# A change to a kernel

A Trainium2 kernel in Tile. Each change is traced through the code before it is run; then its result is given, and at the end why.

## The inputs

From the reference program:

~~~python
D_MODEL = 1024
BATCH = 1
SEQ = 512
DEPTH = 1
DEC_BATCH = 8
DEC_SEQ = 8
PAST_LEN = 4096
PAGE_SIZE = 128
POOL_WINDOWS = (2, 4, 8, 16)
N_POOL_GROUPS = len(POOL_WINDOWS)
D_POOL = D_MODEL // 2
POOL_GROUP = D_POOL // N_POOL_GROUPS
POOL_BUF = max(POOL_WINDOWS) - 1
D_RNN = D_MODEL
N_RNN_BLOCKS = 8
RNN_BLOCK = D_RNN // N_RNN_BLOCKS
RNN_CONV = 4
RG_C = 8.0
N_HEADS = 4
HEAD_DIM = 128
D_Q = N_HEADS * HEAD_DIM
N_MEM = 256
D_MIX = D_POOL + D_RNN + D_Q
N_BRANCH = 3
D_FF = 3 * D_MODEL
FFN_CONV = 3
EPS = 1e-6
kernel_name = "hybrid_pool_rglru_memxattn_decoder_step"
~~~

The reference program's inputs, by name, type and shape:

~~~text
x_prompt: float32 [1, 512, 1024]
x_sample: float32 [8, 8, 1024]
mem_prompt: float32 [1, 256, 1024]
cache_mem_k: float32 [1, 8, 256, 4, 128]
cache_mem_v: float32 [1, 8, 256, 4, 128]
state_pool: float32 [1, 8, 15, 512]
state_rnn_conv: float32 [1, 8, 3, 1024]
state_rnn_h: float32 [1, 8, 1024]
state_ffn_conv: float32 [1, 8, 2, 3072]
g_mix: float32 [1, 1024]
w_in: float32 [1, 1024, 2048]
w_gate: float32 [1, 1024, 3072]
b_gate: float32 [1, 3072]
pool_w: float32 [1, 4, 128, 128]
pool_scale: float32 [1, 512]
rnn_conv_w: float32 [1, 4, 1024]
rnn_conv_b: float32 [1, 1024]
rnn_wa: float32 [1, 8, 128, 128]
rnn_ba: float32 [1, 1024]
rnn_wx: float32 [1, 8, 128, 128]
rnn_bx: float32 [1, 1024]
rnn_lambda: float32 [1, 1024]
g_mem: float32 [1, 1024]
w_k: float32 [1, 1024, 512]
w_v: float32 [1, 1024, 512]
w_br_pool: float32 [1, 512, 1024]
w_br_rnn: float32 [1, 1024, 1024]
w_br_attn: float32 [1, 512, 1024]
w_out: float32 [1, 1024, 1024]
g_ffn: float32 [1, 1024]
w_up: float32 [1, 1024, 6144]
ffn_conv_w: float32 [1, 3, 3072]
ffn_conv_b: float32 [1, 3072]
w_down: float32 [1, 3072, 1024]
g_final: float32 [1024]
~~~

## The kernel

This version passes the check below.

~~~python
from contextlib import ExitStack
import concourse.bass as bass
import concourse.tile as tile
from concourse import mybir
from concourse._compat import with_exitstack
from concourse.masks import make_identity
F32 = mybir.dt.float32
F32R = mybir.dt.float32r
AF = mybir.ActivationFunctionType
ALU = mybir.AluOpType
AX = mybir.AxisListType
PSUM = bass.MemoryType.PSUM
P = 128
NP_ = 512
NS = 64
T = NP_ + NS
TH = T // 2
KD = 8
NFF = 24
NH = 4
NB = 8
MEM = 256
EPS = 1e-6
UW = 612
RW = 600
PW = 720
PN = 711
NFB = 4
NGR = NFF // NFB
NPRE = 4
OPT = {"pool_add": "DDDD", "gx": "D", "ylo": "P", "ixc": "P", "hp": 100, "ahead": 2, "sq": 3, "madd": "P", "hpw": 100}
NUY, NUG, NUS, NUE = 16, 13, 1, 15
C_GMIX, C_GMEM, C_GFFN, C_GFIN = 0, 8, 16, 24
C_PSC = 32
C_RCW = 36
C_RCB = 68
C_BA, C_BX, C_LAM = 76, 84, 92
C_BG = 100
C_FCW = 124
C_FCB = 196
NPAR = 220
@with_exitstack
def tile_hybrid_decoder_step(ctx: ExitStack, tc: tile.TileContext, A: dict):
    nc = tc.nc
    cst = ctx.enter_context(tc.tile_pool(name="cst", bufs=1))
    sm = ctx.enter_context(tc.tile_pool(name="sm", bufs=2))
    ux = ctx.enter_context(tc.tile_pool(name="ux", bufs=4))
    wp = ctx.enter_context(tc.tile_pool(name="wp", bufs=3))
    mix = ExitStack()
    ua = mix.enter_context(tc.tile_pool(name="ua", bufs=1))
    ue = mix.enter_context(tc.tile_pool(name="ue", bufs=NUE))
    mc = mix.enter_context(tc.tile_pool(name="mc", bufs=1))
    psp = mix.enter_context(tc.tile_pool(name="psp", bufs=3, space=PSUM))
    right = {"side": "right", "reuse_waits": "tile"}
    phase = ExitStack()
    pp = phase.enter_context(tc.tile_pool(name="pp", bufs=2, **right))
    FF = {}
    uid, cur = [0], [""]
    def nm(p):
        uid[0] += 1
        return f"{p}{uid[0]}{cur[0]}"
    def unit_of(tag, bufs):
        def al(w=T, dt=F32):
            return ua.tile([P, T], dt, tag=tag, name=nm(tag), bufs=bufs)[:, :w]
        return al
    ty, tg, ts_ = unit_of("y", NUY), unit_of("g", NUG), unit_of("s", NUS)
    def xu(tag, shape, dt=F32R):
        return ux.tile([P] + shape, dt, tag=tag, name=nm(tag))
    def te(w=UW, dt=F32):
        if FF:
            return FF["v"].tile([P, T], dt, tag="v", name=nm("v"))[:, :w]
        return ue.tile([P, UW], dt, tag="e", name=nm("e"))[:, :w]
    def ps():
        return psp.tile([P, 2, 512], F32, tag="ps", name=nm("ps"))
    def eng(c):
        return nc.gpsimd if c == "P" else nc.vector
    def pq():
        if FF:
            return FF["d"].tile([P, 2, 512], F32, tag="d", name=nm("pd"))[:, 0, :]
        return psp.tile([P, 512], F32, tag="pq", name=nm("pq"), bufs=2)
    def f(ap):
        return ap.bitcast(F32)
    def v2(t):
        return t.rearrange("p (a b) -> p a b", a=2)
    def w2(ap):
        return ap if len(ap.shape) == 2 else ap.rearrange("p a b -> p (a b)")
    def sview(t, c0, sw, nb=NB):
        return t[:, c0 : c0 + nb * sw].rearrange("p (b c) -> p b c", b=nb)
    def split_to(hi, lo, src):
        nc.scalar.activation(hi, src, AF.Copy)
        nc.vector.tensor_tensor(lo, src, f(hi), ALU.subtract)
    def split(src, w=T, al=None):
        al = al or ty
        hi, lo = al(w, F32R), al(w, F32R)
        split_to(hi, lo, src)
        return hi, lo
    sched = make_schedule()
    seq = [k for op in sched for k in op_weights(op)]
    def weight_ap(k):
        n, i = k
        return w2(A[n][i])
    class Weights:
        ahead, dma_ahead = 2, 2
        def __init__(self):
            self.raw, self.hl, self.nr, self.ns, self.i = {}, {}, 0, 0, 0
        def load_to(self, i):
            while self.nr <= min(i, len(seq) - 1):
                ap = weight_ap(seq[self.nr])
                w = ap.shape[1]
                t = wp.tile([P, 1024], F32, tag="raw", name=nm("wr"), bufs=2)
                for c in self.parts(self.nr, w):
                    nc.sync.dma_start(t[:, c], ap[:, c])
                self.raw[self.nr] = t[:, :w]
                self.nr += 1
        @staticmethod
        def parts(i, w):
            return tuple(slice(c, c + 256) for c in range(0, 1024, 256)) if i == 0 else (slice(0, w),)
        def first(self):
            t = wp.tile([P, 1024], F32, tag="raw", name=nm("wr"), bufs=2)
            hi = wp.tile([P, 1024], F32R, tag="hi", name=nm("wh"))
            lo = wp.tile([P, 1024], F32R, tag="lo", name=nm("wl"))
            ap = weight_ap(seq[0])
            self.nr = self.ns = 1
            self.hl[0] = (hi, lo)
            for c in self.parts(0, 1024):
                nc.sync.dma_start(t[:, c], ap[:, c])
                split_to(hi[:, c], lo[:, c], t[:, c])
                yield
        def split_to(self, i):
            while self.ns <= min(i, len(seq) - 1):
                self.load_to(self.ns)
                r = self.raw.pop(self.ns)
                w = r.shape[1]
                hi = wp.tile([P, 1024], F32R, tag="hi", name=nm("wh"))[:, :w]
                lo = wp.tile([P, 1024], F32R, tag="lo", name=nm("wl"))[:, :w]
                for c in self.parts(self.ns, w):
                    split_to(hi[:, c], lo[:, c], r[:, c])
                self.hl[self.ns] = (hi, lo)
                self.ns += 1
        def get(self, key):
            i = self.i
            assert seq[i] == key, (seq[i], key)
            self.i += 1
            self.split_to(i)
            out = self.hl.pop(i)
            self.load_to(i + self.dma_ahead)
            if i < 2:
                self.split_to(i + 1)
            elif key[0] == "w_out":
                self.split_to(i + OPT["ahead"])
            else:
                with tc.high_priority(offset=OPT["hp"]):
                    self.split_to(i + OPT["ahead"])
            return out
    W = Weights()
    H288 = (slice(0, 288), slice(288, 576))
    HPS = (slice(0, 256), slice(256, 576))
    def mm3(out, w, xs, halves, first=True, last=True):
        wh, wl = w
        K = len(xs)
        for k in range(K):
            xh, xl = xs[k]
            ks = slice(k * P, (k + 1) * P)
            for i, (a, b) in enumerate(((wh, xh), (wh, xl), (wl, xh))):
                for c, hs in enumerate(halves):
                    nc.tensor.matmul(
                        out[:, c, : hs.stop - hs.start],
                        a[:, ks],
                        b[:, hs],
                        start=(first and k == 0 and i == 0),
                        stop=(last and k == K - 1 and i == 2),
                    )
    def wmm(key, xs, halves):
        w = W.get(key)
        p_ = ps()
        mm3(p_, w, xs, halves)
        return p_
    par = cst.tile([P, NPAR], F32, name="par")
    st_pool = mc.tile([P, 4, NB, 15], F32, name="st_pool")
    st_rnn = mc.tile([P, NB, NB, 3], F32, name="st_rnn")
    st_h = mc.tile([P, NB, NB], F32, name="st_h")
    st_ffn = cst.tile([P, NFF, NB, 2], F32, name="st_ffn")
    so_pool = mc.tile([P, 4, 9, 15], F32, name="so_pool")
    so_rnn = mc.tile([P, NB, 9, 3], F32, name="so_rnn")
    so_h = mc.tile([P, NB, 9], F32, name="so_h")
    so_ffn = cst.tile([P, NFF, 9, 2], F32, name="so_ffn")
    ident = cst.tile([P, P], F32, name="ident")
    ones = cst.tile([P, 1], F32, name="ones")
    dmy = cst.tile([P, 1], F32, name="dmy")
    lam = cst.tile([P, 8], F32, name="lam")
    icnt = cst.tile([P, 16], F32, name="icnt")
    def pc(c):
        return par[:, c : c + 1]
    def rstd_cols(sq, ntok):
        nt = (ntok + P - 1) // P
        p_ = pq()
        r = sm.tile([P, 8], F32, tag="rs", name=nm("rs"))
        v = sm.tile([P, 8], F32, tag="rv", name=nm("rv"))
        s = sm.tile([P, 8], F32, tag="rt", name=nm("rt"))
        nc.gpsimd.memset(v, 1.0)
        for t in range(nt):
            n = min(P, ntok - t * P)
            for i, q_ in enumerate(sq):
                nc.tensor.matmul(
                    p_[:n, t : t + 1], q_[:, t * P : t * P + n], ones, start=(i == 0), stop=(i == len(sq) - 1)
                )
        fl = ntok // P
        nc.vector.tensor_scalar(v[:, :fl], p_[:, :fl], 1.0 / 1024.0, EPS, ALU.mult, ALU.add)
        if nt > fl:
            n = ntok - fl * P
            nc.vector.tensor_scalar(v[:n, fl:nt], p_[:n, fl:nt], 1.0 / 1024.0, EPS, ALU.mult, ALU.add)
        nc.scalar.activation(s, v, AF.Sqrt)
        nc.vector.reciprocal(r, s)
        nc.vector.tensor_tensor(s, r, r, ALU.mult)
        nc.vector.scalar_tensor_tensor(s, s, -0.5, v, ALU.mult, ALU.mult)
        nc.vector.scalar_tensor_tensor(r, s, 1.5, r, ALU.add, ALU.mult)
        return r
    def rstd_bcast(r, ntok, al=None):
        nt = (ntok + P - 1) // P
        out = (al or ts_)(ntok)
        for g in range(0, nt, 4):
            p_ = pq()
            w = min(512, ntok - g * P)
            for t in range(g, min(g + 4, nt)):
                n = min(P, ntok - t * P)
                c = (t - g) * P
                nc.tensor.matmul(
                    p_[:, c : c + n], r[:n, t : t + 1].to_broadcast([n, P]), ident[:n, :n], start=True, stop=True
                )
            nc.scalar.activation(out[:, g * P : g * P + w], p_[:, :w], AF.Copy)
        return out
    class SqSum:
        def __init__(self, w):
            self.acc, self.w = None, w
        def add(self, x, eng=None):
            s = te(self.w)
            nc.scalar.activation(s, x, AF.Square)
            if self.acc is not None:
                (eng or nc.gpsimd).tensor_tensor(s, self.acc, s, ALU.add)
            self.acc = s
    def scaled_split_to(hi, lo, x, gcol):
        nc.scalar.activation(hi, x, AF.Identity, scale=pc(gcol))
        nc.vector.scalar_tensor_tensor(lo, x, pc(gcol), f(hi), ALU.mult, ALU.subtract)
    def scaled_evac(ext, p_, rbt, off, sw, so):
        nc.vector.tensor_tensor(
            v2(ext[:, off : off + NP_]), p_[:, :, :256], v2(rbt[:, :NP_]), ALU.mult
        )
        nc.vector.tensor_tensor(
            sview(ext, off + NP_, sw)[:, :, so:sw], sview(p_[:, 1], 256, 8), sview(rbt, NP_, 8), ALU.mult
        )
    S = {}
    def op_start():
        nc.sync.dma_start(par, A["par"])
        nc.gpsimd.memset(ones, 1.0)
        nc.scalar.activation(dmy, ones, AF.Sqrt)
        make_identity(nc, ident)
        xg, xs = [], []
        wf = W.first()
        for k in range(KD):
            next(wf, None)
            x = te(T)
            nc.sync.dma_start(x, A["xT"][:, k, :])
            xs.append(x)
            xt = xu(("xa", "xb")[k % 2], [2, T])
            hi, lo = xt[:, 0], xt[:, 1]
            scaled_split_to(hi, lo, x, C_GMIX + k)
            xg.append((hi, lo))
            if k == 4:
                W.load_to(1)
        for c in range(16):
            nc.gpsimd.memset(icnt[:, c : c + 1], 1.0 / (c + 1))
        S["xg"], S["xs"] = xg, xs
    def op_states():
        nc.sync.dma_start(st_rnn, A["st_rnn"])
        nc.sync.dma_start(st_pool, A["st_pool"])
    def op_rstd_x():
        nc.sync.dma_start(lam, A["par"][:, C_LAM : C_LAM + 8])
        nc.sync.dma_start(st_h, A["st_h"])
        nc.sync.dma_start(st_ffn, A["st_ffn"])
        sq = SqSum(T)
        for k in range(OPT["sq"], KD):
            sq.add(S["xs"][k], nc.vector)
        pa = None
        for k in range(OPT["sq"]):
            s = te(T)
            nc.gpsimd.tensor_tensor(s, S["xs"][k], S["xs"][k], ALU.mult)
            if pa is not None:
                nc.gpsimd.tensor_tensor(s, pa, s, ALU.add)
            pa = s
        nc.vector.tensor_tensor(sq.acc, sq.acc, pa, ALU.add)
        S["rb"] = rstd_bcast(rstd_cols((sq.acc,), T), T)
    sp8 = cst.tile([P, 8], F32, name="sp8")
    nsp8 = cst.tile([P, 8], F32, name="nsp8")
    def op_lambda():
        nlam, alam, ey, den, s2, pol = (sm.tile([P, 8], F32, tag=f"l{i}", name=f"lam{i}", bufs=1) for i in range(6))
        nc.vector.tensor_scalar(nlam, lam, -1.0, None, ALU.mult)
        nc.vector.tensor_tensor(alam, lam, nlam, ALU.max)
        nc.scalar.activation(ey, alam, AF.Exp, scale=-1.0)
        nc.vector.tensor_scalar(den, ey, 2.0, None, ALU.add)
        nc.vector.reciprocal(den, den)
        nc.vector.tensor_tensor(ey, ey, den, ALU.mult)
        nc.vector.tensor_tensor(s2, ey, ey, ALU.mult)
        nc.vector.memset(pol, 1.0 / 19.0)
        for d in (17, 15, 13, 11, 9, 7, 5, 3, 1):
            nc.vector.tensor_tensor(pol, pol, s2, ALU.mult)
            nc.vector.tensor_scalar(pol, pol, 1.0 / d, None, ALU.add)
        nc.vector.tensor_tensor(pol, pol, ey, ALU.mult)
        nc.vector.tensor_scalar(nlam, nlam, 0.0, None, ALU.max)
        nc.vector.scalar_tensor_tensor(pol, pol, 2.0, nlam, ALU.mult, ALU.add)
        nc.vector.tensor_scalar(sp8, pol, 8.0, None, ALU.mult)
        nc.vector.tensor_scalar(nsp8, pol, -8.0, None, ALU.mult)
    RH = (slice(0, 300), slice(300, 600))
    y_rnn = [None] * 8
    y_pool = [None] * 4
    wab = {}
    def load_wab(n):
        if n > 7:
            return
        r = pp.tile([P, 256], F32, tag="rab", name=nm("rab"), bufs=3)
        nc.sync.dma_start(r, A["wab"][n])
        with tc.high_priority(offset=OPT["hpw"]):
            hi = pp.tile([P, 256], F32R, tag="hab", name=nm("hab"), bufs=3)
            lo = pp.tile([P, 256], F32R, tag="lab", name=nm("lab"), bufs=3)
            split_to(hi, lo, r)
        wab[n] = (hi, lo)
    def op_pool_w():
        praw = te(512)
        nc.sync.dma_start(praw, w2(A["pool_w"]))
        S["pw"] = split(praw, 512, te)
    def op_rnn_mm(n):
        ext = te()
        nc.gpsimd.memset(ext[:, 0:3], 0.0)
        nc.gpsimd.tensor_copy(sview(ext, 515, 11)[:, :, 0:3], st_rnn[:, n])
        S["rp", n] = ext, wmm(("w_in", 4 + n), S["xg"], HPS)
    def op_rnn_conv(n):
        ext, p_ = S.pop(("rp", n))
        load_wab(n)
        scaled_evac(ext, p_, S["rb"], 3, 11, 3)
        nc.gpsimd.tensor_copy(so_rnn[:, n], sview(ext, 512, 11, 9)[:, :, 0:3])
        xc = te(RW)
        cw = C_RCW + 4 * n
        nc.vector.tensor_scalar(xc, ext[:, 0:RW], pc(cw), pc(C_RCB + n), ALU.mult, ALU.add)
        for j in range(1, 4):
            nc.vector.scalar_tensor_tensor(xc, ext[:, j : j + RW], pc(cw + j), xc, ALU.mult, ALU.add)
        S["xc", n] = xc
        S["xch", n] = split(xc, RW, te)
    def op_rnn_gate(n):
        xc, xs = S.pop(("xc", n)), [S.pop(("xch", n))]
        hi, lo = wab.pop(n)
        out = []
        for e, bc in enumerate((C_BA, C_BX)):
            es = slice(e * P, (e + 1) * P)
            t = te(RW)
            for hs in RH:
                p_ = pq()
                mm3(p_.unsqueeze(1), (hi[:, es], lo[:, es]), xs, (hs,))
                nc.scalar.activation(t[:, hs], p_[:, :300], AF.Sigmoid, bias=pc(bc + n))
            out.append(t)
        r, i = out
        eng(OPT["ixc"]).tensor_tensor(i, i, xc, ALU.mult)
        S["r", n], S["gx", n] = r, i
    def op_rnn_a(n):
        r = S.pop(("r", n))
        a, th = te(), te()
        nc.scalar.activation(a[:, :RW], r, AF.Exp, scale=nsp8[:, n : n + 1])
        nc.scalar.activation(th[:, :RW], r, AF.Tanh, scale=sp8[:, n : n + 1])
        nc.scalar.activation(r, a[:, :RW], AF.Square)
        nc.vector.scalar_tensor_tensor(th[:, :RW], r, 1.0, th[:, :RW], ALU.add, ALU.mult)
        S["a", n] = a, th
    def op_rnn_b(n):
        a, th = S.pop(("a", n))
        gx = S.pop(("gx", n))
        nc.scalar.activation(th[:, :RW], th[:, :RW], AF.Sqrt)
        eng(OPT["gx"]).tensor_tensor(gx, gx, th[:, :RW], ALU.mult)
        nc.gpsimd.memset(sview(a, 512, 11)[:, :, 2], 0.0)
        nc.gpsimd.tensor_copy(sview(gx, 512, 11)[:, :, 2], st_h[:, n])
        hs = th
        nc.vector.tensor_tensor_scan(hs[:, :RW], a[:, :RW], gx, 0.0, ALU.mult, ALU.add)
        nc.gpsimd.tensor_copy(so_h[:, n], sview(hs, 511, 11, 9)[:, :, 0])
        hi, lo = ty(T, F32R), ty(T, F32R)
        for o, i in ((lambda t: t[:, :NP_], hs[:, :NP_]), (lambda t: sview(t, NP_, 8), sview(hs, 512, 11)[:, :, 3:11])):
            nc.scalar.activation(o(hi), i, AF.Copy)
            eng(OPT["ylo"]).tensor_tensor(o(lo), i, f(o(hi)), ALU.subtract)
        y_rnn[n] = (hi, lo)
    def op_pool_mm(g):
        ext = pp.tile([P, PW], F32, tag="pe", name=nm("pext"), bufs=2)
        nc.gpsimd.memset(ext[:, 0:15], 0.0)
        nc.gpsimd.tensor_copy(sview(ext, 527, 23)[:, :, 0:15], st_pool[:, g])
        S["pp", g] = ext, wmm(("w_in", g), S["xg"], HPS)
    def op_pool_win(g):
        ext, p_ = S.pop(("pp", g))
        scaled_evac(ext, p_, S["rb"], 15, 23, 15)
        nc.gpsimd.tensor_copy(so_pool[:, g], sview(ext, 512, 23, 9)[:, :, 0:15])
        cur, sh, c0 = ext, 1, 0
        for _ in range(g + 1):
            nxt = pp.tile([P, PW], F32, tag="pw", name=nm("pw"), bufs=3)
            c0 += sh
            eng(OPT["pool_add"][g]).tensor_tensor(nxt[:, c0:PN], cur[:, c0:PN], cur[:, c0 - sh : PN - sh], ALU.add)
            cur, sh = nxt, sh * 2
        S["pc", g] = cur, ext
    def op_pool_d(g):
        cur, ext = S.pop(("pc", g))
        wnd = 2 << g
        d = pp.tile([P, PW], F32, tag="pw", name=nm("pd"), bufs=3)[:, :T]
        nc.vector.scalar_tensor_tensor(
            d[:, :NP_], cur[:, 15 : 15 + NP_], 1.0 / wnd, ext[:, 15 : 15 + NP_], ALU.mult, ALU.subtract
        )
        nc.vector.scalar_tensor_tensor(
            sview(d, NP_, 8), sview(cur, 527, 23)[:, :, 15:23], 1.0 / wnd,
            sview(ext, 527, 23)[:, :, 15:23], ALU.mult, ALU.subtract,
        )
        tmp = sm.tile([P, 16], F32, tag="pt", name=nm("pt"))
        nc.vector.tensor_tensor(tmp[:, : wnd - 1], cur[:, 15 : 15 + wnd - 1], icnt[:, : wnd - 1], ALU.mult)
        nc.vector.tensor_tensor(d[:, : wnd - 1], tmp[:, : wnd - 1], ext[:, 15 : 15 + wnd - 1], ALU.subtract)
        S["pd", g] = split(d, T, te)
    def op_pool_out(g):
        pwh, pwl = S["pw"]
        gs = slice(g * P, (g + 1) * P)
        hi, lo = ty(T, F32R), ty(T, F32R)
        xs = [S.pop(("pd", g))]
        for hs in H288:
            p2 = pq()
            mm3(p2.unsqueeze(1), (pwh[:, gs], pwl[:, gs]), xs, (hs,))
            scaled_split_to(hi[:, hs], lo[:, hs], p2[:, :TH], C_PSC + g)
        y_pool[g] = (hi, lo)
    merged = [None] * 8
    y_attn = []
    gates = {}
    def op_gate(b, m):
        p_ = wmm(("w_gate", 8 * b + m), S["xg"], H288)
        g = (tg if b < 2 else te if m < 4 else ty)(T)
        nc.vector.tensor_tensor(v2(g), p_[:, :, :TH], v2(S["rb"]), ALU.mult)
        nc.scalar.activation(g, g, AF.Sigmoid, bias=pc(C_BG + 8 * b + m))
        gates[b, m] = g
        if (b, m) == (2, 7):
            nc.scalar.activation(dmy, g[:, :1], AF.Sqrt)
    def op_branch(b, m):
        nm_, ys = (("br_pool", y_pool), ("br_rnn", y_rnn), ("br_attn", y_attn))[b]
        g = gates.pop((b, m))
        p_ = wmm((nm_, m), ys, H288)
        nc.vector.tensor_tensor(v2(g), p_[:, :, :TH], v2(g), ALU.mult)
        if b == 0:
            merged[m] = g
        else:
            eng("D" if b == 2 and m in (4, 6, 7) else OPT["madd"]).tensor_tensor(merged[m], merged[m], g, ALU.add)
    def op_mem():
        memg = []
        sqm = SqSum(512)
        for k2 in range(4):
            x = te(512)
            nc.sync.dma_start(x, w2(A["memT"][:, 2 * k2 : 2 * k2 + 2, :]))
            hi, lo = te(512, F32R), te(512, F32R)
            for e in range(2):
                s = slice(e * MEM, (e + 1) * MEM)
                scaled_split_to(hi[:, s], lo[:, s], x[:, s], C_GMEM + 2 * k2 + e)
                memg.append((hi[:, s], lo[:, s]))
            sqm.add(x)
        S["memg"] = memg
        S["sqm"] = sqm
    def op_rstd_m():
        sqm = S.pop("sqm")
        sq = te(MEM)
        nc.gpsimd.tensor_tensor(sq, sqm.acc[:, :MEM], sqm.acc[:, MEM:512], ALU.add)
        S["rm"] = rstd_cols((sq,), MEM)
        S["rmb"] = rstd_bcast(S["rm"], MEM, te)
    kT, vT = [None] * 2, [None] * 2
    def op_k_mm(hp):
        p_ = pq()
        for e in range(2):
            w = W.get(("w_k", 2 * hp + e))
            mm3(p_[:, e * MEM : (e + 1) * MEM].unsqueeze(1), w, S["memg"], (slice(0, MEM),))
        S["kp", hp] = p_
    def op_k(hp):
        p_ = S.pop(("kp", hp))
        ko = te(512)
        nc.vector.tensor_tensor(v2(ko), v2(p_), S["rmb"].unsqueeze(1).to_broadcast([P, 2, MEM]), ALU.mult)
        nc.gpsimd.dma_start(w2(A["o_k"][:, 2 * hp : 2 * hp + 2, :]), ko)
        kT[hp] = split(ko, 512)
    def op_v():
        vps = ps()
        for c in range(4):
            wh, wl = W.get(("w_v", c))
            for k2 in range(2):
                k = 2 * c + k2
                mh, ml = S["memg"][k]
                for mt in range(2):
                    ms = slice(mt * P, (mt + 1) * P)
                    ws = slice(k2 * 512, (k2 + 1) * 512)
                    for i, (a, b) in enumerate(((mh, wh), (mh, wl), (ml, wh))):
                        nc.tensor.matmul(
                            vps[:, mt, :], a[:, ms], b[:, ws], start=(k == 0 and i == 0), stop=(k == 7 and i == 2)
                        )
        for mt in range(2):
            vo = te(512)
            nc.vector.tensor_scalar(vo, vps[:, mt, :], S["rm"][:, mt : mt + 1], None, ALU.mult)
            nc.gpsimd.dma_start(A["o_v"][:, mt, :], vo)
            vT[mt] = split(vo, 512)
    SC = 128.0 ** -0.5
    def softmax(src, np_):
        mx = sm.tile([P, 2], F32, tag="mx", name=nm("mx"), bufs=4)
        ssum = sm.tile([P, 2], F32, tag="ssum", name=nm("ss"), bufs=4)
        nc.vector.tensor_reduce(mx[:np_], src, AX.X, ALU.max)
        nc.vector.tensor_scalar(mx[:np_], mx[:np_], -SC, None, ALU.mult)
        pt = te(512)
        for h in range(2):
            nc.scalar.activation(
                pt[:np_, h * MEM : (h + 1) * MEM], src[:, h, :], AF.Exp, scale=SC,
                bias=mx[:np_, h : h + 1], accum_out=ssum[:np_, h : h + 1],
            )
        nc.vector.reciprocal(ssum[:np_], ssum[:np_])
        for h in range(2):
            hs = slice(h * MEM, (h + 1) * MEM)
            nc.vector.tensor_scalar(pt[:np_, hs], pt[:np_, hs], ssum[:np_, h : h + 1], None, ALU.mult)
        return pt
    qs = [None] * 4
    qmask = [None] * 2
    def op_open_attn():
        phase.close()
        S["at"] = phase.enter_context(tc.tile_pool(name="at", bufs=2, **right))
        for g in range(2):
            qmask[g] = te()
            nc.gpsimd.memset(qmask[g], 0.0)
    def op_q(h):
        p_ = wmm(("w_in", 12 + h), S["xg"], HPS)
        qt = te(T)
        rb = S["rb"]
        nc.vector.tensor_tensor(v2(qt[:, :NP_]), p_[:, :, :256], v2(rb[:, :NP_]), ALU.mult)
        nc.vector.tensor_tensor(qt[:, NP_:], p_[:, 1, 256:320], rb[:, NP_:], ALU.mult)
        for g in range(2):
            nc.gpsimd.tensor_copy(sview(qmask[g], h * P, 40, 4)[:, :, 0:8], sview(qt, NP_ + 32 * g, 8, 4))
        qs[h] = split(qt[:, :NP_], NP_)
    def op_score(hp, i):
        ts_ = slice(i * P, (i + 1) * P)
        kh, kl = kT[hp]
        sp = v2(pq())
        for e in range(2):
            ks = slice(e * MEM, (e + 1) * MEM)
            qh, ql = qs[2 * hp + e]
            for j, (a, b) in enumerate(((qh, kh), (qh, kl), (ql, kh))):
                nc.tensor.matmul(sp[:, e, :MEM], a[:, ts_], b[:, ks], start=(j == 0), stop=(j == 2))
        S["pt", hp, i] = softmax(sp, P)
    def op_ptrans(hp, i):
        pt = S.pop(("pt", hp, i))
        half, s = i // 2, i % 2
        if s == 0:
            S["pth", hp, half] = [
                tuple(S["at"].tile([P, 512], F32R, tag="pth", name=nm("pth"), bufs=4) for _ in range(2)) for _ in range(2)
            ]
        tp = pq()
        for c in range(0, 512, P):
            nc.tensor.transpose(tp[:, c : c + P], pt[:, c : c + P], ident)
        for e in range(2):
            ph, pl = S["pth", hp, half][e]
            src = v2(tp[:, e * 256 : (e + 1) * 256])
            dh, dl = (v2(t)[:, :, s * P : (s + 1) * P] for t in (ph, pl))
            split_to(dh, dl, src)
    def op_pv(hp, half):
        if half == 0:
            al = ty if hp else tg
            for _ in range(2):
                y_attn.append((al(T, F32R), al(T, F32R)))
        op = ps()
        pt = S.pop(("pth", hp, half))
        hs = slice(half * 256, (half + 1) * 256)
        for e in range(2):
            hd = slice((2 * hp + e) * P, (2 * hp + e + 1) * P)
            ph, pl = pt[e]
            for mt in range(2):
                vh, vl = vT[mt]
                cs = slice(mt * 256, (mt + 1) * 256)
                for j, (a, b) in enumerate(((vh, ph), (vh, pl), (vl, ph))):
                    nc.tensor.matmul(
                        op[:, e, :256], a[:, hd], b[:, cs],
                        start=(mt == 0 and j == 0), stop=(mt == 1 and j == 2),
                    )
            oh, ol = y_attn[2 * hp + e]
            split_to(oh[:, hs], ol[:, hs], op[:, e, :256])
    def kv_load(nm_, b):
        t = S["at"].tile([P, 1024], F32, tag="kv", name=nm(nm_), bufs=4)
        nc.sync.dma_start(t, w2(A[nm_][b]))
        return t
    def op_sscore():
        sp = v2(pq())
        for b in range(NB):
            g, r = divmod(b, 4)
            kc = kv_load("ck", b)
            for e in range(NH):
                nc.tensor.matmul(
                    sp[32 * e : 32 * e + 32, g, :],
                    qmask[g][:, e * P + r * 32 : e * P + r * 32 + 32],
                    kc[:, e * MEM : (e + 1) * MEM],
                    start=(r == 0), stop=(r == 3),
                )
        S["spt"] = softmax(sp, P)
    def op_strans():
        pt = S.pop("spt")
        tp = pq()
        pm = []
        for c in range(4):
            t = te()
            nc.gpsimd.memset(t, 0.0)
            pm.append(t)
        for c in range(4):
            nc.tensor.transpose(tp[:, c * P : (c + 1) * P], pt[:, c * P : (c + 1) * P], ident)
        for c in range(4):
            for e in range(NH):
                dst = sview(pm[c], e * P, 40, 4)[:, :, 0:8]
                src = sview(tp, c * P + e * 32, 8, 4)
                if e % 2:
                    nc.scalar.activation(dst, src, AF.Copy)
                else:
                    nc.vector.tensor_copy(dst, src)
        S["pm"] = pm
    def op_spv():
        pm = S.pop("pm")
        op = pq()
        for b in range(NB):
            g, r = divmod(b, 4)
            vc = kv_load("cv", b)
            for mt in range(2):
                for e in range(NH):
                    nc.tensor.matmul(
                        op[32 * e : 32 * e + 32, g * P : (g + 1) * P],
                        pm[2 * g + mt][:, e * P + r * 32 : e * P + r * 32 + 32],
                        vc[:, mt * 512 + e * P : mt * 512 + (e + 1) * P],
                        start=(r == 0 and mt == 0), stop=(r == 3 and mt == 1),
                    )
        so = te(256)
        nc.vector.tensor_copy(so, op[:, :256])
        S["so"] = so
    def op_sout():
        so = S.pop("so")
        tp = pq()
        for g in range(2):
            nc.tensor.transpose(tp[:, g * P : (g + 1) * P], so[:, g * P : (g + 1) * P], ident)
        for e in range(NH):
            oh, ol = y_attn[e]
            src = v2(tp[:, :256])[:, :, e * 32 : (e + 1) * 32]
            split_to(v2(oh[:, NP_:]), v2(ol[:, NP_:]), src)
    h = [None] * 8
    def op_store_mix():
        nc.gpsimd.dma_start(A["o_pool"], so_pool)
        nc.gpsimd.dma_start(A["o_rnn"], so_rnn)
        nc.gpsimd.dma_start(A["o_h"], so_h)
    def op_load_h(m):
        if m == 0:
            phase.close()
            S["fp"] = phase.enter_context(tc.tile_pool(name="fp", bufs=1, **right))
            S["h"] = S["fp"].tile([P, KD, T], F32, tag="h", name="h")
        h[m] = S["h"][:, m, :]
        nc.sync.dma_start(h[m], A["xT"][:, m, :])
    mgh = {}
    def op_msplit(m):
        for c, tag in enumerate(("xa", "xb")):
            if (c, m // 2) not in mgh:
                mgh[c, m // 2] = xu(tag, [2, 2, TH])
            t = mgh[c, m // 2][:, m % 2]
            split_to(t[:, 0], t[:, 1], merged[m][:, H288[c]])
    def op_ffn():
        mix.close()
        ff = ExitStack()
        def pool(name, bufs, space=None):
            kw = {} if space is None else {"space": space}
            return ff.enter_context(tc.tile_pool(name=name, bufs=bufs, reuse_waits="tile", **kw))
        fb, fr, fs, fu = pool("fb", 1), pool("fr", 2), pool("fs", 3), pool("fu", 6)
        fv = pool("fv", 5)
        pb, pd = pool("pb", 4, PSUM), pool("pd", 2, PSUM)
        hrs = ExitStack()
        hr = hrs.enter_context(tc.tile_pool(name="hr", bufs=1, reuse_waits="tile"))
        FF.update(v=fv, d=pd)
        S["h3"] = S["h"]
        def bank():
            return pb.tile([P, 512], F32, tag="b", name=nm("pb"))
        def tu():
            return fu.tile([P, TH], F32, tag="u", name=nm("u"))
        def bt(i, w=1152):
            return fb.tile([P, 1152], F32R, tag=f"b{i}", name=nm(f"b{i}_"))[:, :w]
        def raw():
            return wp.tile([P, 1024], F32, tag="raw", name=nm("wr"), bufs=2)
        def ring():
            return (
                wp.tile([P, 1024], F32R, tag="hi", name=nm("wh")),
                wp.tile([P, 1024], F32R, tag="lo", name=nm("wl")),
            )
        def single():
            return (
                fs.tile([P, 512], F32R, tag="sh", name=nm("sh")),
                fs.tile([P, 512], F32R, tag="sl", name=nm("sl")),
            )
        def k4(ap):
            return ap.rearrange("p (k t) -> p k t", k=4)
        wo = {}
        def wo_load(m):
            r = raw()
            nc.sync.dma_start(r, weight_ap(("w_out", m)))
            wo[m] = bt(2 * m - 6, 1024), bt(2 * m - 5, 1024)
            split_to(*wo[m], r)
        hw = [[None, None], [None, None]]
        sqs = {}
        def out_mm(c, m, ks_=range(8), p_=None):
            p_ = bank() if p_ is None else p_
            wh, wl = wo[m]
            for k in ks_:
                x = mgh[c, k // 2][:, k % 2]
                ks = slice(k * P, (k + 1) * P)
                for i, (a, b) in enumerate(((wh, 0), (wh, 1), (wl, 0))):
                    nc.tensor.matmul(
                        p_[:, :TH], a[:, ks], x[:, b], start=(k == 0 and i == 0), stop=(k == 7 and i == 2)
                    )
            return p_
        def out_post(c, m, p_):
            hs = h[m][:, H288[c]]
            nc.vector.tensor_tensor(hs, p_[:, :TH], hs, ALU.add)
            s = tu()
            nc.scalar.activation(s, hs, AF.Square)
            if m == 0:
                sqs[c] = [s]
            elif m < 7:
                nc.gpsimd.tensor_tensor(s, sqs[c][0], s, ALU.add)
                sqs[c] = [s]
            else:
                sqs[c].append(s)
            nc.scalar.activation(hw[c][m // 4][:, m % 4, :], hs, AF.Identity, scale=pc(C_GFFN + m))
        def bcast(r):
            p_ = pq()
            for t in range(3):
                n = min(P, TH - t * P)
                nc.tensor.matmul(
                    p_[:, t * P : t * P + n], r[:n, t : t + 1].to_broadcast([n, P]), ident[:n, :n],
                    start=True, stop=True,
                )
            return p_[:, :TH].unsqueeze(1).to_broadcast([P, 4, TH])
        def norm(c, i, rl):
            nc.vector.tensor_tensor(hw[c][i], hw[c][i], rl, ALU.mult)
        B = {}
        def form(name, i, src):
            hi, lo = k4(bt(2 * i)), k4(bt(2 * i + 1))
            split_to(hi, lo, src)
            B[name] = hi, lo
        wu = A["w_up"]
        R, SR, DR, WA, WS, W1, WD = {}, {}, {}, {}, {}, {}, {}
        def load_R(j):
            R[j] = fr.tile([P, 1536], F32, tag="R", name=nm("R"))
            nc.sync.dma_start(R[j][:, 512:], w2(wu[j][:, 2:4]))
            nc.sync.dma_start(R[j][:, :512], wu[j][:, 0])
        def load_S(j):
            SR[j] = raw() if j > 2 else xu("xb" if j else "xa", [1152], F32)[:, :1024]
            nc.sync.dma_start(SR[j], w2(wu[j][:, 0:2]))
            nc.gpsimd.dma_start(SR[j], w2(wu[j][:, 1:3]), accum_op=ALU.add)
        def load_D(g, q):
            DR[g, q] = raw()
            nc.sync.dma_start(DR[g, q], A["w_down"][g, q])
        def load_A(j):
            R["A", j] = raw()
            nc.sync.dma_start(R["A", j], w2(wu[j][:, 2:4]))
        def prep_A(j):
            WA[j] = ring()
            r = R.pop(("A", j)) if ("A", j) in R else R[j][:, 512:]
            split_to(*WA[j], r)
        def prep_S2(j):
            r = R[j]
            nc.vector.tensor_tensor(r[:, 512:1024], r[:, 512:1024], SR[j][:, :512], ALU.add)
            W1[j, 6] = single()
            split_to(*W1[j, 6], r[:, 512:1024])
        def prep_S(j):
            WS[j] = ring()
            split_to(*WS[j], SR[j])
        def prep_22(j):
            W1[j, 4] = single()
            split_to(*W1[j, 4], R[j][:, :512])
        def prep_S4(j):
            r = R[j]
            nc.vector.tensor_tensor(r[:, 1024:], r[:, 1024:], r[:, 512:1024], ALU.add)
            W1[j, 3] = single()
            split_to(*W1[j, 3], r[:, 1024:])
        def prep_D(g, q):
            WD[g, q] = ring()
            split_to(*WD[g, q], DR.pop((g, q)))
        def prod(p_, w, c0, x, first=True):
            wh, wl = w
            xh, xl = B[x]
            for k in range(4):
                ks = slice(c0 + k * P, c0 + (k + 1) * P)
                for i, (a, b) in enumerate(((wh, xh), (wh, xl), (wl, xh))):
                    nc.tensor.matmul(
                        p_[:, :TH], a[:, ks], b[:, k, :],
                        start=(first and k == 0 and i == 0), stop=(k == 3 and i == 2),
                        skip_group_check=not first,
                    )
        C = {}
        def P1(j):
            C["b1", j] = bank()
            prod(C["b1", j], WA[j], 0, "B11")
            C["u", j] = tu()
            nc.scalar.activation(C["u", j], C["b1", j][:, :TH], AF.Copy)
        def P2(j):
            p_ = C.pop(("b1", j))
            prod(p_, WA.pop(j), 512, "B21", first=False)
            C["v", j] = te(T)
            nc.scalar.activation(C["v", j][:, :TH], p_[:, :TH], AF.Copy)
        def P6(j):
            p_ = bank()
            prod(p_, W1.pop((j, 6)), 0, "T2")
            u = C["u", j]
            nc.vector.tensor_tensor(u, p_[:, :TH], u, ALU.subtract)
        def P7(j):
            C["b7", j] = p_ = bank()
            prod(p_, WS[j], 512, "T3")
            C["u3", j] = tu()
            nc.vector.tensor_tensor(C["u3", j], p_[:, :TH], C["u", j], ALU.add)
        def P5(j):
            C["b5", j] = p_ = bank()
            prod(p_, WS.pop(j), 0, "T1")
            u3 = C.pop(("u3", j))
            C["x", j] = ext = FF["x"].tile([P, UW], F32, tag="x", name=nm("ext"))
            nc.gpsimd.memset(ext[:, 0:2], 0.0)
            nc.gpsimd.tensor_copy(sview(ext, 514, 10)[:, :, 0:2], st_ffn[:, j])
            n = NP_ - TH
            nc.vector.tensor_tensor(ext[:, 2 + TH : 2 + NP_], u3[:, :n], p_[:, :n], ALU.subtract)
            nc.vector.tensor_tensor(
                sview(ext, 514, 10)[:, :, 2:10], sview(u3, n, 8), sview(p_, n, 8), ALU.subtract
            )
        def P4(j):
            p_ = C.pop(("b7", j))
            prod(p_, W1.pop((j, 4)), 0, "T4", first=False)
            ext = C["x", j]
            nc.vector.tensor_tensor(ext[:, 2 : 2 + TH], p_[:, :TH], C["u", j], ALU.add)
        def conv(j):
            ext = C["x", j]
            nc.gpsimd.tensor_copy(so_ffn[:, j], sview(ext, 512, 10, 9)[:, :, 0:2])
            gc = FF["x"].tile([P, UW], F32, tag="x", name=nm("gc"))
            cw = C_FCW + 3 * j
            nc.scalar.activation(gc[:, :592], ext[:, 0:592], AF.Identity, scale=pc(cw), bias=pc(C_FCB + j))
            for q_ in range(1, 3):
                nc.vector.scalar_tensor_tensor(
                    gc[:, :592], ext[:, q_ : q_ + 592], pc(cw + q_), gc[:, :592], ALU.mult, ALU.add
                )
            nc.scalar.activation(ext[:, :NP_], gc[:, :NP_], AF.Gelu_apprx_tanh)
            nc.scalar.activation(sview(ext, NP_, 8), sview(gc, 512, 10)[:, :, 2:10], AF.Gelu_apprx_tanh)
        def P3(j):
            p_ = C.pop(("b5", j))
            prod(p_, W1.pop((j, 3)), 0, "B22", first=False)
            nc.vector.tensor_tensor(C["v", j][:, TH:], p_[:, :TH], C.pop(("u", j)), ALU.subtract)
        prods = {}
        def post(j):
            v, ext = C.pop(("v", j)), C.pop(("x", j))
            nc.gpsimd.tensor_tensor(v, v, ext[:, :T], ALU.mult)
            t = xu(("xa", "xb")[j % 2], [2, T])
            prods[j] = t[:, 0], t[:, 1]
            split_to(t[:, 0], t[:, 1], v)
        def down(g, m):
            wh, wl = WD[g, m // 2]
            p_ = pd.tile([P, 2, 512], F32, tag="d", name=nm("pd"))
            for k in range(NFB):
                xh, xl = prods[g * NFB + k]
                ks = slice((m % 2) * 512 + k * P, (m % 2) * 512 + (k + 1) * P)
                for i, (a, b) in enumerate(((wh, xh), (wh, xl), (wl, xh))):
                    for c, hs in enumerate(H288):
                        nc.tensor.matmul(
                            p_[:, c, :TH], a[:, ks], b[:, hs],
                            start=(k == 0 and i == 0), stop=(k == NFB - 1 and i == 2),
                        )
            nc.vector.tensor_tensor(v2(h[m]), p_[:, :, :TH], v2(h[m]), ALU.add)
        wo[0], wo[1], wo[2] = (W.get(("w_out", m)) for m in range(3))
        hw[0] = [hr.tile([P, 4, TH], F32, tag=f"r{i}", name=nm("hr")) for i in range(2)]
        for m in range(8):
            if m + 3 < 8:
                wo_load(m + 3)
            if m == 0:
                first2 = [out_mm(0, i, range(7)) for i in range(2)]
            out_post(0, m, out_mm(0, m, (7,), first2[m]) if m < 2 else out_mm(0, m))
        hw[1] = [xu("xa", [4, TH], F32) for i in range(2)]
        xt2 = xu("xa", [4, TH], F32)
        load_S(0)
        for m in range(8):
            out_post(1, m, out_mm(1, m))
            if m == 0:
                r1 = rstd_cols(sqs[0], TH)
                load_R(0)
            if m == 2:
                rl1 = bcast(r1)
                norm(0, 0, rl1)
                norm(0, 1, rl1)
                form("B11", 5, hw[0][0])
                form("B21", 6, hw[0][1])
                load_R(1)
                load_A(2)
                load_A(3)
            if m == 3:
                prep_A(0)
            if m == 5:
                prep_A(1)
            if m == 6:
                prep_A(2)
                prep_S2(0)
            if m == 7:
                prep_22(0)
                prep_S4(0)
        P1(0)
        load_S(1)
        load_S(2)
        r2 = rstd_cols(sqs[1], TH)
        P1(1)
        prep_A(3)
        rl2 = bcast(r2)
        norm(1, 0, rl2)
        norm(1, 1, rl2)
        P2(0)
        x11, x21 = hw[0]
        x12, x22 = hw[1]
        nc.vector.tensor_tensor(x11, x11, x12, ALU.subtract)
        nc.vector.tensor_tensor(xt2, x22, x11, ALU.add)
        form("T2", 0, xt2)
        P2(1)
        prep_S(0)
        load_S(3)
        load_R(2)
        P1(2)
        nc.vector.tensor_tensor(x12, x12, x22, ALU.subtract)
        P1(3)
        form("T3", 1, x12)
        P2(2)
        P2(3)
        def first_steps(k):
            if k == 0:
                form("T1", 2, x11)
            elif k == 1:
                nc.vector.tensor_tensor(x21, x21, xt2, ALU.subtract)
                form("T4", 3, x21)
                hrs.close()
                FF["x"] = pool("fx", 4)
            elif k == 2:
                form("B22", 4, x22)
        for j in range(NFF):
            pre = j < NPRE
            g, q = j // NFB - 1, j % NFB
            n = j + 1
            more = n < NFF
            npre = n < NPRE
            late = 0 < j <= NPRE
            if not pre:
                P1(j)
                if more:
                    prep_A(n)
            P6(j)
            if j == 0:
                first_steps(0)
            if more and pre and not npre:
                prep_A(n)
            if more:
                prep_S2(n)
            if not pre:
                P2(j)
            P7(j)
            if j == 0:
                first_steps(1)
            if more:
                prep_S(n)
                if 3 < n + 1 < NFF:
                    load_S(n + 1)
            P5(j)
            if j == 0:
                first_steps(2)
            if late:
                conv(j - 1)
            P4(j)
            if not pre:
                conv(j)
            if more:
                prep_22(n)
            if late:
                post(j - 1)
            P3(j)
            if more:
                prep_S4(n)
                if n + 2 < NFF:
                    load_R(n + 2)
            if not pre:
                post(j)
                down(g, 2 * q)
            if more and not npre:
                load_D(n // NFB - 1, n % NFB)
                prep_D(n // NFB - 1, n % NFB)
            if not pre:
                down(g, 2 * q + 1)
        nc.gpsimd.dma_start(A["o_ffn"], so_ffn)
        last = NGR - 1
        for q in range(4):
            r = raw()
            nc.sync.dma_start(r, A["w_down"][last, q])
            WD[last, q] = bt(2 * q, 1024), bt(2 * q + 1, 1024)
            split_to(*WD[last, q], r)
        FC = (slice(0, 320), slice(320, 576))
        def last_mm(c, m):
            cs = FC[c]
            n = cs.stop - cs.start
            wh, wl = WD[last, m // 2]
            p_ = bank()
            for k in range(NFB):
                xh, xl = prods[last * NFB + k]
                ks = slice((m % 2) * 512 + k * P, (m % 2) * 512 + (k + 1) * P)
                for i, (a, b) in enumerate(((wh, xh), (wh, xl), (wl, xh))):
                    nc.tensor.matmul(
                        p_[:, :n], a[:, ks], b[:, cs],
                        start=(k == 0 and i == 0), stop=(k == NFB - 1 and i == 2),
                    )
            hc = h[m][:, cs]
            nc.vector.tensor_tensor(hc, p_[:, :n], hc, ALU.add)
            if m == 0:
                S["sqf", c] = SqSum(n)
            if m < 7:
                S["sqf", c].add(hc)
            else:
                s7 = te(n)
                nc.scalar.activation(s7, hc, AF.Square)
                S["sq7", c] = s7
            nc.scalar.activation(hc, hc, AF.Identity, scale=pc(C_GFIN + m))
        def fin_cols(c):
            cs = FC[c]
            S["fr", c] = rstd_cols((S["sqf", c].acc, S["sq7", c]), cs.stop - cs.start)
        def final(c):
            cs = FC[c]
            n = cs.stop - cs.start
            r = S["fr", c]
            rl = pq()
            for t in range((n + P - 1) // P):
                w = min(P, n - t * P)
                nc.tensor.matmul(
                    rl[:, t * P : t * P + w], r[:w, t : t + 1].to_broadcast([w, P]), ident[:w, :w],
                    start=True, stop=True,
                )
            for q_ in range(4):
                ms = slice(2 * q_, 2 * q_ + 2)
                hc = S["h"][:, ms, cs]
                nc.vector.tensor_tensor(hc, hc, rl[:, :n].unsqueeze(1).to_broadcast([P, 2, n]), ALU.mult)
                (nc.sync, nc.scalar)[q_ % 2].dma_start(A["yT"][:, ms, cs], hc)
        for m in range(8):
            last_mm(0, m)
        for m in range(7):
            last_mm(1, m)
            if m == 1:
                fin_cols(0)
            if m == 3:
                final(0)
        last_mm(1, 7)
        fin_cols(1)
        final(1)
        ff.close()
    L = locals()
    for op in sched:
        cur[0] = "_" + "_".join(str(x) for x in op if not isinstance(x, tuple))
        L["op_" + op[0]](*op[1:])
    phase.close()
def op_weights(op):
    k, a = op[0], op[1:]
    if k == "rnn_mm":
        return [("w_in", 4 + a[0])]
    if k == "pool_mm":
        return [("w_in", a[0])]
    if k == "gate":
        return [("w_gate", 8 * a[0] + a[1])]
    if k == "branch":
        return [(("br_pool", "br_rnn", "br_attn")[a[0]], a[1])]
    if k == "k_mm":
        return [("w_k", 2 * a[0]), ("w_k", 2 * a[0] + 1)]
    if k == "v":
        return [("w_v", c) for c in range(4)]
    if k == "q":
        return [("w_in", 12 + a[0])]
    if k == "ffn":
        return [("w_out", m) for m in range(3)]
    return []
OPS = {
    "a": "start", "j": "states", "x": "rstd_x", "W": "pool_w", "L": "lambda",
    "r": "rnn_mm", "c": "rnn_conv", "R": "rnn_gate", "A": "rnn_a", "B": "rnn_b",
    "p": "pool_mm", "w": "pool_win", "d": "pool_d", "o": "pool_out", "g": "gate", "b": "branch",
    "m": "mem", "K": "k_mm", "M": "rstd_m", "k": "k", "V": "v", "N": "open_attn", "Q": "q", "S": "score",
    "T": "ptrans", "P": "pv", "s": "sscore", "t": "strans", "v": "spv", "z": "sout",
    "h": "load_h", "H": "msplit", "Y": "store_mix", "X": "ffn",
}
MIX = """
    a x j r0 c0 g01 p3 r1 W R0 g00 p2 c1 L R1 w3 w2 d3 r2 A0 A1 p1 r3 w1 c2 B1 o3 g02 R2 B0 d2 p0 c3 d1 w0 g03
    A2 o1 R3 r4 d0 r5 o2 A3 B3 g04 o0 g05 B2 c4 b02 b01 c5 g06 R5 b03 A5 g07 B5 b00 R4 A4 r6 B4 c6 g10 b07 b05
    r7 b06 R6 A6 c7 g11 R7 A7 g12 g16 B6 b04 B7 g13 g14 b10 g15 b11 b12 g17 b13 m b14 K0 b15 b17 N M Q0 k0 Q1 K1
    k1 b16 S01 S00 Q2 T00 V S02 T01 Q3 S03 P00 s T02 T03 S10 S11 S12 T10 g20 t T11 P01 g21 S13 T12 v P10 g23 T13
    g22 P11 z g24 b20 h0 g25 b21 g26 H0 h1 H1 b22 h2 Y h3 b25 b26 b23 g27 H3 b24 b27 H2 H6 h4 H5 h5 h6 H4 h7 H7
    X
"""
def make_schedule():
    return [(OPS[t[0]],) + tuple(int(c) for c in t[1:]) for t in MIX.split()]
_OUTS = {
    "yT": (P, KD, T),
    "o_pool": (P, 4, 9, 15),
    "o_rnn": (P, NB, 9, 3),
    "o_h": (P, NB, 9),
    "o_ffn": (P, NFF, 9, 2),
    "o_k": (P, NH, MEM),
    "o_v": (P, 2, 512),
}
def kernel(**inputs):
    import numpy as np
    import concourse.bacc as _bacc
    import concourse.tile as _tile
    from concourse import mybir as _mybir
    from concourse.bass_utils import run_bass_kernel_spmd as _run
    I = {k: np.asarray(v) for k, v in inputs.items()}
    C = np.ascontiguousarray
    def feat(a):
        n = a.shape[-1] // P
        return np.moveaxis(a.reshape(a.shape[:-1] + (n, P)), -1, 0)
    def mtiles(w):
        k, m = w.shape
        return C(w.reshape(k // P, P, m // P, P).transpose(2, 1, 0, 3))
    def up_blocks(w):
        b = w.reshape(2, 4, P, 2, NFF, P).transpose(4, 2, 3, 0, 1, 5)
        return C(np.stack([b[:, :, 0, 1], b[:, :, 0, 0], b[:, :, 1, 0], b[:, :, 1, 1]], 2).reshape(NFF, P, 4, 512))
    xall = np.concatenate([I["x_prompt"].reshape(NP_, 1024), I["x_sample"].reshape(NS, 1024)], 0)
    arr = {
        "xT": C(xall.reshape(T, KD, P).transpose(2, 1, 0)),
        "memT": C(I["mem_prompt"].reshape(MEM, KD, P).transpose(2, 1, 0)),
        "w_in": mtiles(I["w_in"][0]),
        "w_gate": mtiles(I["w_gate"][0]),
        "w_k": mtiles(I["w_k"][0]),
        "w_v": C(I["w_v"][0].reshape(4, 2, P, 512).transpose(0, 2, 1, 3)),
        "br_pool": mtiles(I["w_br_pool"][0]),
        "br_rnn": mtiles(I["w_br_rnn"][0]),
        "br_attn": mtiles(I["w_br_attn"][0]),
        "w_out": mtiles(I["w_out"][0]),
        "w_up": up_blocks(I["w_up"][0]),
        "w_down": C(I["w_down"][0].reshape(NGR, NFB, P, 4, 2, P).transpose(0, 3, 2, 4, 1, 5).reshape(NGR, 4, P, 1024)),
        "wab": C(np.concatenate([I["rnn_wa"][0], I["rnn_wx"][0]], axis=2)),
        "pool_w": C(I["pool_w"][0].transpose(1, 0, 2)),
    }
    par = [
        feat(I["g_mix"][0]), feat(I["g_mem"][0]), feat(I["g_ffn"][0]), feat(I["g_final"]),
        feat(I["pool_scale"][0]),
        feat(I["rnn_conv_w"][0]).transpose(0, 2, 1).reshape(P, 32),
        feat(I["rnn_conv_b"][0]), feat(I["rnn_ba"][0]), feat(I["rnn_bx"][0]), feat(I["rnn_lambda"][0]),
        feat(I["b_gate"][0]),
        feat(I["ffn_conv_w"][0]).transpose(0, 2, 1).reshape(P, 72),
        feat(I["ffn_conv_b"][0]),
    ]
    arr["par"] = C(np.concatenate(par, axis=1))
    arr["st_pool"] = C(feat(I["state_pool"][0]).transpose(0, 3, 1, 2))
    arr["st_rnn"] = C(feat(I["state_rnn_conv"][0]).transpose(0, 3, 1, 2))
    arr["st_h"] = C(feat(I["state_rnn_h"][0]).transpose(0, 2, 1))
    arr["st_ffn"] = C(feat(I["state_ffn_conv"][0]).transpose(0, 3, 1, 2))
    arr["ck"] = C(I["cache_mem_k"][0].transpose(0, 3, 2, 1))
    arr["cv"] = C(I["cache_mem_v"][0].reshape(NB, 2, P, 512).transpose(0, 2, 1, 3))
    nc = _bacc.Bacc("TRN2", target_bir_lowering=False, num_devices=1)
    aps = {}
    for k, a in arr.items():
        aps[k] = nc.dram_tensor(f"in_{k}", a.shape, _mybir.dt.from_np(a.dtype), kind="ExternalInput").ap()
    for k, s in _OUTS.items():
        aps[k] = nc.dram_tensor(k, s, F32, kind="ExternalOutput").ap()
    with _tile.TileContext(nc) as tc:
        tile_hybrid_decoder_step(tc, aps)
    r = _run(nc, [{f"in_{k}": a for k, a in arr.items()}], core_ids=[0]).results[0]
    y = np.asarray(r["yT"]).transpose(2, 1, 0).reshape(T, 1024)
    def unfeat(a, ax):
        a = np.asarray(a)
        a = np.moveaxis(a, (1, 0), (-2, -1))
        return C(a.reshape(a.shape[:-2] + (a.shape[-2] * P,)))
    o_pool = unfeat(r["o_pool"], 0)
    o_rnn = unfeat(r["o_rnn"], 0)
    o_h = unfeat(r["o_h"], 0)
    o_ffn = unfeat(r["o_ffn"], 0)
    k = C(np.asarray(r["o_k"]).transpose(2, 1, 0))[None, None]
    v = C(np.asarray(r["o_v"]).transpose(1, 0, 2).reshape(MEM, NH, P))[None, None]
    return (
        C(y[:NP_]).reshape(1, NP_, 1024), C(y[NP_:]).reshape(NB, 8, 1024),
        o_pool[None, :1], o_rnn[None, :1], o_h[None, :1], o_ffn[None, :1],
        k, v,
        o_pool[None, 1:], o_rnn[None, 1:], o_h[None, 1:], o_ffn[None, 1:],
    )
~~~

## The check

Each version is built for the chip and then run in the instruction-level simulator with its race detector on. The run must end, and the outputs must be finite and agree with the reference within bounds. A version can fail by a data race, a semaphore race, a deadlock, NaN or inf, wrong values, a read of memory that it has not written, or a refusal by the build. The simulator fills memory that was never written with NaN and refuses most reads of bytes that still belong to an earlier tile. Tile gives a tile its slot at its first write; tiles of one tag take their slots in the order in which the code first writes them, while other ready work may be reordered; a deadlock over slots is found when the kernel is built.

## Change 1, to the kernel above

~~~diff
--- before.py
+++ after.py
@@ -381,6 +381,8 @@
         for o, i in ((lambda t: t[:, :NP_], hs[:, :NP_]), (lambda t: sview(t, NP_, 8), sview(hs, 512, 11)[:, :, 3:11])):
             nc.scalar.activation(o(hi), i, AF.Copy)
             eng(OPT["ylo"]).tensor_tensor(o(lo), i, f(o(hi)), ALU.subtract)
+        if n == 1:
+            nc.scalar.activation(dmy, f(hi)[:, :1], AF.Sigmoid)
         y_rnn[n] = (hi, lo)
     def op_pool_mm(g):
         ext = pp.tile([P, PW], F32, tag="pe", name=nm("pext"), bufs=2)
@@ -520,6 +522,9 @@
         for g in range(2):
             qmask[g] = te()
             nc.gpsimd.memset(qmask[g], 0.0)
+        S["pm0"] = [te() for _ in range(4)]
+        for t in S["pm0"]:
+            nc.gpsimd.memset(t, 0.0)
     def op_q(h):
         p_ = wmm(("w_in", 12 + h), S["xg"], HPS)
         qt = te(T)
@@ -595,11 +600,7 @@
     def op_strans():
         pt = S.pop("spt")
         tp = pq()
-        pm = []
-        for c in range(4):
-            t = te()
-            nc.gpsimd.memset(t, 0.0)
-            pm.append(t)
+        pm = S["pm0"]
         for c in range(4):
             nc.tensor.transpose(tp[:, c * P : (c + 1) * P], pt[:, c * P : (c + 1) * P], ident)
         for c in range(4):
~~~

### Trace

1. The hunks in order.
 - `op_rnn_b`: for `n == 1` one ScalarE activation reads `f(hi)[:, :1]` (tag `y`, SBUF) and writes `dmy` ([P, 1], SBUF).
 - `op_open_attn`: four `te()` tiles, kept as `S["pm0"]`, each memset on gpsimd right after the two `qmask` memsets. They use tag `e` of pool `ue`.
 - `op_strans`: the four `te()` calls and memsets go, and `pm = S["pm0"]` takes their place.

2. The Sigmoid on `dmy`. Does anything write `hi` first? In the loop just above it, `nc.scalar.activation(o(hi), i, AF.Copy)` with `t[:, :NP_]` writes column 0 before the new read. `f` is a bitcast between two 4-byte dtypes. SBUF to SBUF is legal for ScalarE, and the shapes [P, 1] match. `dmy` is only a destination of other activations, so its value reaches no output. The tile `hi` is held until `br_rnn` anyway, so no slot is held longer. This hunk is harmless.

3. Names and shapes of `pm0`. `op_open_attn` (token `N`) comes before `op_strans` (token `t`) in `MIX`, so the name exists. `te()` gives [P, 612] F32 as before. The largest view, `sview(pm[c], e * P, 40, 4)` at e = 3, spans columns 384 to 544, inside 612. The memset covers all 612 columns, so `op_spv` would read only written bytes. The contents are right; only the lifetime has grown, from `t`..`v` to `N`..`v`.

4. Can tag `e` hold them? `NUY, NUG, NUS, NUE = 16, 13, 1, 15` and `bufs=NUE` give 15 slots. `FF` is empty until `op_ffn`, so every `te` here draws on these. The sequence is `m b14 K0 b15 b17 N M Q0 k0 Q1 K1 k1 b16 ... V`.

5. Live tiles on reaching `N`.
 - `op_mem`, k2 = 0: `x`, `hi`, `lo` and the square `s` take slots. `x` is last read by `sqm.add(x)`. `hi` and `lo` are stored in `memg`.
 - k2 = 1: another `hi`, `lo`; the new `s` absorbs the old `acc`, which is then free.
 - k2 = 3, the last: `memg` refers to 4 × 2 = 8 tiles, and `sqm.acc` is one more, so 9 stay live.
 - `K0` reads `memg` into PSUM and allocates no `e` tile. `b14`, `b15`, `b17` reuse gates from tag `g`.
 - Older users have ended: `S["pw"]` is last read at `o0`, and the recurrent tiles are last read by `B7`.

6. Through `N`. Two `qmask` tiles make 11. They are read next in `Q0`..`Q3` and `s`, all later. The four `pm0` tiles make 12, 13, 14, 15. Their later accesses are in `t` and `v`. All 15 slots are now occupied.

7. `M` follows: `sq = te(MEM)`, first written by `nc.gpsimd.tensor_tensor(sq, sqm.acc[:, :MEM], sqm.acc[:, MEM:512], ALU.add)`. Which tile could yield a slot for `sq`?
 - `sqm.acc`: that very instruction is its last reader, so it cannot be released before it.
 - `memg`: `K1` and `V` read all eight tiles. `op_v` stands after `M`, and its result needs `vo = te(512)` scaled by `S["rm"]`, which is computed from `sq`. Its matmuls need no `e` tile, but the `K1` and `V` matmuls come after `k0` and others in the code, so could they be advanced? Step 8 takes this up.
 - `qmask`: the copies in `op_q` read `qt`, a later `te` tile.
 - `pm0`: `op_strans` fills them from `pt` of the sample softmax, also a later `te` tile.

8. Could the `memg` readers run early and free eight slots? Releasing any `memg` tile needs matmuls of `op_v`. Its weights follow those of `Q0`, `Q1`, `b16` and `Q2` through the ring `hi`/`lo` of three buffers and `ps` of three buffers. `Q0`'s evacuation writes `qt = te(T)`, first written after `sq` in tag order, so its `ps` tile stays held; `Q1` and `Q2` hold two more, and `b16` and `vps` want further `ps` tiles beyond three. First writes in a tag keep code order, so `vps` cannot overtake them. The same order keeps the `pm0` memsets ahead of `sq`. The circle is closed: sixteen tiles are wanted at once from fifteen slots.

9. Before the change the same place held 8 + 1 + 2 = 11, so `sq` was the twelfth and `rmb` had room. The removed memsets in `op_strans` took no needed wait away.

10. Weighing. The Sigmoid and the moved contents are sound. The slot shortage at `M` does not depend on timing: `sq` waits for a slot whose holders all wait, directly or through other rings, on `sq`. The forecast is that scheduling at build time finds a deadlock over tag `e`, before any simulation.

Verdict before the run: it deadlocks (chance of passing: 3 in 100).

### Result

The version deadlocked.

~~~text
DeadlockException: Deadlock detected!
Tile rv770_ffn_5673 (needed by I-5675, InstMemset from kernel.py::200) is waiting for a slot of tag 'rv' of pool 'sm' (bufs=2); all of that tag's slots are held by rv443_rstd_m_3284, rv727_ffn_5375.
Tile ck543_sscore_3911 (needed by I-3912, InstDMACopy from kernel.py::585) is waiting for a slot of tag 'kv' of pool 'at' (bufs=4); all of that tag's slots are held by ck539_sscore_3887, ck540_sscore_3893, ck541_sscore_3899, ck542_sscore_3905.
Tile e440_rstd_m_3280 (needed by I-3281, InstTensorTensor from kernel.py::465) is waiting for a slot of tag 'e' of pool 'ue' (bufs=15); all of that tag's slots are held by e400_mem_2991, e401_mem_2992, e404_mem_3001, e405_mem_3002, e408_mem_3012, e409_mem_3013, e412_mem_3023, e413_mem_3024, e414_mem_3029, e434_open_attn_3268, e435_open_attn_3270, e436_open_attn_3272, e437_open_attn_3273, e438_open_attn_3274, e439_open_attn_3275.
Tile wh487_q_2_3596 (needed by I-3598, InstActivation from kernel.py::90) is waiting for a slot of tag 'hi' of pool 'wp' (bufs=3); all of that tag's slots are held by wh448_q_0_3302, wh458_q_1_3373, wh475_branch_1_6_3505.
Tile ps498_v_3671 (needed by I-3678, InstMatmult from kernel.py::492) is waiting for a slot of tag 'ps' of pool 'psp' (bufs=3); all of that tag's slots are held by ps450_q_0_3306, ps460_q_1_3377, ps489_q_2_3600.
Tile wr502_v_3690 (needed by I-3691, InstDMACopy from kernel.py::112) is waiting for a slot of tag 'raw' of pool 'wp' (bufs=2); all of that tag's slots are held by wr486_q_2_3594, wr499_v_3672.
If the tiles on a line above must be live at the same time, raise bufs= for their tag or give some of them another tag.
  line 1157, in kernel: with _tile.TileContext(nc) as tc:
~~~

## Trying a fix

Steps 5 to 8 found it. The `e` line's holders are eight `memg` tiles (e400 to e413), `sqm.acc` e414, `qmask` e434 and e435, and `pm0` e436 to e439; e440 is `sq`. A repair must allocate `pm0` once `op_v` stops needing `memg`.

~~~diff
--- before.py
+++ after.py
@@ -498,4 +498,7 @@
             nc.gpsimd.dma_start(A["o_v"][:, mt, :], vo)
             vT[mt] = split(vo, 512)
+        S["pm0"] = [te() for _ in range(4)]
+        for t in S["pm0"]:
+            nc.gpsimd.memset(t, 0.0)
     SC = 128.0 ** -0.5
     def softmax(src, np_):
@@ -523,7 +526,4 @@
             qmask[g] = te()
             nc.gpsimd.memset(qmask[g], 0.0)
-        S["pm0"] = [te() for _ in range(4)]
-        for t in S["pm0"]:
-            nc.gpsimd.memset(t, 0.0)
     def op_q(h):
         p_ = wmm(("w_in", 12 + h), S["xg"], HPS)
~~~

`M` through `b16` regain the old `e` tile order, and `V` is the last reader of the eight `memg` tiles. After it, two `qmask`, four `pm0`, at most a few pending softmax tiles, `qt`, `vo`, `so` and the gates of `g20` to `g23`, as far as they are live together, stay under fifteen. `V` still precedes `t`, so the zeros are ready before `op_strans` writes. The Sigmoid is unchanged and no memory is added. The remaining risk is an unforeseen wait between rings, judged small. Chance of passing: 93 in 100.

The patched version passed the check.

The run confirms that four `pm0` tiles fit once first written after `op_v`; the patched version was not run on a chip. The patch cures the fault and gives up only the memsets at `N`: they stay earlier than `t`. The Sigmoid passed with it, not alone. In the cause, "A repair must allocate `pm0` once `op_v`" is false: the message also offers another tag or larger `bufs=`.

## Why change 1 failed

The section on the check states the deciding rule: a tag's tiles take slots at first write, in code order. A tile with no slot is stuck when every holder's release waits, directly or through other rings, on that tile.

Before the change the four tiles were first written in `op_strans`, after `V` had finished with `memg`, so `M` found free slots.

On a chip. The build stops while the instructions are being ordered, so no program exists and nothing reaches a chip.

The trace in hindsight. Steps 5 to 8 decided it; the result settles the doubt whether `memg` could be freed early: it could not.

Step 6 is false in "They are read next in `Q0`..`Q3` and `s`": `op_q` writes `qmask`, and only `op_sscore` reads it. Step 8 is false in "`b16` and `vps` want further `ps` tiles beyond three": `b16` precedes Q2 in code and its evacuation needs no `e` tile, and Q2 already holds ps489, so only `vps` waits. Step 8 also omits `K1`'s two weights, which come between those of Q1 and `b16` and, by the look-ahead, are wh448 and wh458.

The patched version shows that the early memsets need not go back to `op_strans`: a place behind `op_v` is enough.

To carry over. When a tile's first write is moved earlier in a shared tag, count the tag's live tiles at its new place and at every later first write up to the tile's old place. Where they fill the slots, check whether any holder can be released without the tile that waits.
